# A change to a kernel

A Trainium2 kernel in raw Bass. Each change is traced through the code before it is run; then its result is given, and at the end why.

## The inputs

From the reference program:

~~~python
D_MODEL = 2048
BATCH = 1
SEQ = 256
DEPTH = 1
CHUNK = 64
Q_BLOCK = 128
ROPE_THETA = 10000.0
EPS = 1e-6
NEG = -1e30
A_HEADS = 8
A_QK_DIM = 64
A_V_DIM = 2 * A_QK_DIM
A_WIDTH = A_HEADS * A_V_DIM
B_HEADS = 16
B_KV_HEADS = 4
B_HEAD_DIM = 64
B_WIDTH = B_HEADS * B_HEAD_DIM
B_KV_WIDTH = B_KV_HEADS * B_HEAD_DIM
WINDOW = 128
WINDOW_CHUNKS = WINDOW // CHUNK
D_FF = 5632
CONV_WIDTH = 3
IN_SIZES = (A_HEADS * 2 * A_QK_DIM, A_HEADS * 2 * A_QK_DIM, A_WIDTH,
            B_WIDTH, B_KV_WIDTH, B_KV_WIDTH, D_MODEL, D_MODEL)
IN_WIDTH = sum(IN_SIZES)
N_MOD = 6
kernel_name = "hybrid_diffattn_swa_convffn_block"
_drawn_inputs = setup_inputs
def setup_inputs(seed: int = 0) -> dict:
    key = jax.random.key(seed)
    ks = jax.random.split(key, 24)
    L, D = DEPTH, D_MODEL
    f32 = jnp.float32
    def nrm(k, shape, s):
        return jax.random.normal(k, shape, f32) * s
    return {
        "x": nrm(ks[0], (BATCH, SEQ, D), 1.0),
        "c": nrm(ks[1], (BATCH, D), 1.0),
        "w_mod": nrm(ks[2], (L, D, N_MOD * D), 0.5 * D ** -0.5),
        "b_mod": nrm(ks[3], (L, N_MOD * D), 0.01),
        "g_pre_mix": 1.0 + nrm(ks[4], (L, D), 0.05),
        "g_post_mix": 1.0 + nrm(ks[5], (L, D), 0.05),
        "w_in": nrm(ks[6], (L, D, IN_WIDTH), D ** -0.5),
        "lambda_q1": nrm(ks[7], (L, A_QK_DIM), 0.1),
        "lambda_k1": nrm(ks[8], (L, A_QK_DIM), 0.1),
        "lambda_q2": nrm(ks[9], (L, A_QK_DIM), 0.1),
        "lambda_k2": nrm(ks[10], (L, A_QK_DIM), 0.1),
        "g_subln": 1.0 + nrm(ks[11], (L, A_V_DIM), 0.05),
        "w_proj_a": nrm(ks[12], (L, A_WIDTH, D), A_WIDTH ** -0.5),
        "w_proj_b": nrm(ks[13], (L, B_WIDTH, D), B_WIDTH ** -0.5),
        "sinks": nrm(ks[14], (L, B_HEADS), 0.5),
        "w_o": nrm(ks[15], (L, D, D), D ** -0.5),
        "g_pre_ffn": 1.0 + nrm(ks[16], (L, D), 0.05),
        "g_post_ffn": 1.0 + nrm(ks[17], (L, D), 0.05),
        "w_up": nrm(ks[18], (L, D, 2 * D_FF), D ** -0.5),
        "conv_w": nrm(ks[19], (L, CONV_WIDTH, 2 * D_FF), CONV_WIDTH ** -0.5),
        "conv_b": nrm(ks[20], (L, 2 * D_FF), 0.01),
        "w_down": nrm(ks[21], (L, D_FF, D), D_FF ** -0.5),
    }
def setup_inputs(seed=0):
    import zlib
    import numpy as np
    out = dict(_drawn_inputs(seed))
    spreads = {}
    factors = {'b_mod': 3.306,
     'g_pre_mix': 3.949,
     'g_post_mix': 3.579,
     'lambda_q1': 46.32,
     'lambda_k1': 64.0,
     'lambda_q2': 32.69,
     'lambda_k2': 50.164,
     'g_subln': 3.69,
     'sinks': 64.0,
     'g_pre_ffn': 2.965,
     'g_post_ffn': 4.076,
     'conv_b': 8.0}
    for name, (base, spread) in spreads.items():
        noise = np.random.default_rng([zlib.crc32(name.encode()), seed]).standard_normal(out[name].shape)
        drawn = base * np.exp(spread * noise) if base else spread * noise
        out[name] = __import__('jax').numpy.asarray(drawn.astype(out[name].dtype))
    for name, factor in factors.items():
        out[name] = (out[name] * factor).astype(out[name].dtype)
    return out
~~~

## The kernel

This version passes the check below. Parts that the changes do not touch are left out, as marked.

~~~python
from contextlib import ExitStack
import numpy as np
import concourse.bass as bass
from concourse import mybir
from concourse.bass import ds
ALU = mybir.AluOpType
ACT = mybir.ActivationFunctionType
AX = mybir.AxisListType
F32 = mybir.dt.float32
F32R = mybir.dt.float32r
BF16 = mybir.dt.bfloat16
P = 128
D = 2048
S = 256
# ... lines 15 to 19 left out
QA, KA, VA, QB, KB, VB, GA, GB = 0, 1024, 2048, 3072, 4096, 4352, 4608, 6656
# ... lines 21 to 33 left out
RAW = 4
HL = 2
NBLK = 4
W_K2048, W_K1024, W_DOWN = 8, 4, KF // 2
MU = 256
MU_A = 512
# ... lines 40 to 47 stand in the diff
E_AT, PT_AT, STAGE_AT = 0, 1536, 2688
Y_AT, YF_AT = 768, 1536
VEC_AT, LAM_AT = 1536, 2304
XN_AT, NORM_AT, SQ_AT = 512, 1536, 2688
CONV_AT, GELU_AT, U_AT, Z_AT, ZSQ_AT = 0, 1024, 1536, 1536, 2560
SCRATCH = 3712
class Tally:
    def __init__(self, sem):
        self.sem, self.k, self.step = sem, 0, None
# ... lines 57 to 67 left out
def build(nc, x, c, w_mod, b_mod, g_pre_mix, g_post_mix, w_in, lq1, lk1, lq2, lk2, g_subln,
          w_proj_a, w_proj_b, sinks, w_o, g_pre_ffn, g_post_ffn, w_up, conv_w, conv_b, w_down,
          identity_in, cos_in, sin_in, mask_q_in, mask_k_in, out):
    with ExitStack() as ctx:
        def sb(name, shape, dt=F32):
            return ctx.enter_context(nc.sbuf_tensor(name, shape, dt))
        def sem(name):
            return ctx.enter_context(nc.semaphore(name))
        raw = sb("raw", [P, RAW, 1024])
        w_hi = sb("w_hi", [P, HL, 2, 512], F32R)
        w_lo = sb("w_lo", [P, HL, 2, 512], F32R)
# ... lines 79 to 92 left out
        acc = sb("acc", [P, 2, MU])
# ... lines 94 to 102 left out
        def at(name, offset, shape, dt=F32):
            return nc.alloc_sbuf_tensor_at(name, shape, dt, offset=base + offset)
        KB1 = 1024
        x_tok = at("x_tok", 0, [P, NT, D])
        rot = at("rot", 0, [P, 26, S])
        sig = at("sig", 0, [P, 2 * KD, S])
        q_raw = at("q_raw", 32 * KB1, [P, 26, S])
        y_ab = at("y_ab", 32 * KB1, [P, 16, 2 * S], F32R)
        y_t = at("y_t", 32 * KB1, [P, KD, S])
        v_tok = at("v_tok", 64 * KB1, [P, NT, 1280])
        mask_f = at("mask_f", 64 * KB1, [2, 128 + 768])
        qk = at("qk", 74 * KB1, [P, 26, S])
        k_dup = at("k_dup", 100 * KB1, [P, B_KV_HEADS, S])
# ... lines 116 to 122 stand in the diff
        psum = ctx.enter_context(nc.psum_tensor("psum", [P, 8, 512], F32))
        def scr(off, *shape):
            n = int(np.prod(shape))
            v = scratch[:, off:off + n]
            if len(shape) == 2:
                v = v.rearrange("p (a b) -> p a b", a=shape[0])
            return v
        cos_t, sin_t = scr(0, S), scr(S, S)
# ... lines 131 to 137 stand in the diff
        block_done = sem("block_done")
        block_free = sem("block_free")
        mac_step = sem("mac_step")
        acc_joined = sem("acc_joined")
        mod_summed = sem("mod_summed")
        mod_kept = sem("mod_kept")
        s_vec, s_x, s_const, s_att_in = sem("s_vec"), sem("s_x"), sem("s_const"), sem("s_att_in")
        s_ones, s_c = sem("s_ones"), sem("s_c")
        s_vec_tr, s_vec_kept, s_silu, s_sig = sem("s_vec_tr"), sem("s_vec_kept"), sem("s_silu"), sem("s_sig")
        s_xtr, s_xt = sem("s_xtr"), sem("s_xt")
        sq_ready, sq_used = sem("sq_ready"), sem("sq_used")
        s_mean, s_root, s_rstd = sem("s_mean"), sem("s_root"), sem("s_rstd")
        norm_f, norm_hi, h_ready = sem("norm_f"), sem("norm_hi"), sem("h_ready")
        v_chain = sem("v_chain")
        s_lam_in, s_lam = sem("s_lam_in"), sem("s_lam")
        qk_cos, rot_done, rope_done, dup_done, staged = (sem("qk_cos"), sem("rot_done"), sem("rope_done"),
                                                         sem("dup_done"), sem("staged"))
        s_scores, s_nmax, s_exp, s_es_in, s_es = sem("s_scores"), sem("s_nmax"), sem("s_exp"), sem("s_es_in"), sem("s_es")
        s_comb, s_ptr, s_pt, s_pv = sem("s_comb"), sem("s_ptr"), sem("s_pt"), sem("s_pv")
        s_ssq, s_split, s_sqrt, s_y, s_ytr, y_ready = (sem("s_ssq"), sem("s_split"), sem("s_sqrt"), sem("s_y"),
                                                       sem("s_ytr"), sem("y_ready"))
        sq_joined = sem("sq_joined")
        summed = sem("summed")
        s_gate, merged = sem("s_gate"), sem("merged")
        conv_step, s_gelu, act_step, act_ready = sem("conv_step"), sem("s_gelu"), sem("act_step"), sem("act_ready")
        z_ready, z_tr, z_kept = sem("z_ready"), sem("z_tr"), sem("z_kept")
# ... lines 164 to 170 stand in the diff
                  ("down", 2, 44, 2, "W" * 44, 0)]
# ... lines 172 to 180 stand in the diff
            pos[name] = dict(w=w, g=g, r=r, m=m, its=its, ws=ws, gs=gs, pat=pat, us=us, used=w - g)
            w, g, r, m = w + its * ws, g + its * gs, r + its * len(pat), m + its * us
        UNITS = m
        assert (UNITS + MU_SHIFT) * MU == N_MOD * D
        def spots(pat):
            return [p for p, kind in enumerate(pat) if kind == "W"] + [len(pat), len(pat) + 1]
        def per_token(v):
# ... lines 188 to 193 stand in the diff
        mod_v = w_mod[0].rearrange("(q k p) n -> q p k n", p=P, k=4)
        mod_a = w_mod[0].rearrange("(q k p) n -> q p k n", p=P, k=2)
        in_v = w_in[0].rearrange("(q k p) n -> q p k n", p=P, k=2)
        pa_v = w_proj_a[0].rearrange("(q k p) n -> q p k n", p=P, k=2)
        pb_v = w_proj_b[0].rearrange("(q k p) n -> q p k n", p=P, k=2)
        wo_v = w_o[0].rearrange("(q k p) n -> q p k n", p=P, k=2)
        up_v = w_up[0].rearrange("(q k p) n -> q p k n", p=P, k=2)
# ... lines 201 to 206 stand in the diff
        def raw_m(j):
            return raw[:, j].rearrange("p (k n) -> p k n", k=4)
        @block.sync
        def _(sp):
            def slot_free(st, i, p, before=None):
                q, n = pos[st], i
                if p < RAW and before:
                    q = pos[before]
                    n = q["its"]
                back = len(q["pat"]) if p < RAW else 0
                seen = q["pat"][:p - RAW + 1 + back]
                us, ws = (q["us"], q["ws"]) if back else (0, 0)
                if seen[-1] == "M":
                    sp.wait_ge(mac_step, 16 * (q["m"] - us) + 16 * q["us"] * n + 4 * seen.count("M"))
                else:
                    sp.wait_ge(lo_ready, CREDIT + q["w"] - ws + q["ws"] * n + seen.count("W"))
            def load_m(m, quarter, j):
                sp.dma_start(raw_m(j), mod_v[quarter][:, :, ds(MU * (m + MU_SHIFT), MU)]).then_inc(landed[j], 32)
            def stage(st, i, sources, before=None):
                q = pos[st]
                for p, kind in enumerate(q["pat"]):
                    slot_free(st, i, p, before)
                    k = q["pat"][:p].count(kind)
                    if kind == "M":
                        load_m(q["m"] + q["us"] * i + k // 4, k % 4, p % RAW)
                        continue
                    parts = sources(i, k)
                    for n, part in enumerate(parts):
                        dst = raw_w(p % RAW) if len(parts) == 1 else raw_w(p % RAW)[:, :, 256 * n:256 * n + 256]
                        sp.dma_start(dst, part).then_inc(landed[p % RAW], 32 // len(parts))
# ... lines 237 to 243 stand in the diff
                load_a(0, k, k % RAW_A)
            def load_next(i, first):
                for p, kind in enumerate(WITH_NEXT):
# ... lines 247 to 272 stand in the diff
                stage("gate", i, cols(in_v, GA))
            with loop(sp, 4) as i:
                stage("proj", i, lambda i, n: [(pa_v if n < 4 else pb_v)[n % 4][:, :, ds(512 * i, 512)]])
            with loop(sp, 4) as i:
                stage("wo", i, cols(wo_v, 0))
            def up(first):
                return lambda i, n: [up_v[n][:, :, ds(256 * (i + first), 256)],
                                     up_v[n][:, :, ds(D_FF + 256 * (i + first), 256)]]
            stage("up0", 0, up(0))
# ... lines 282 to 286 left out
            with loop(sp, 2) as i:
                stage("down", i, lambda i, n: [dn_v[n % W_DOWN][:, :, ds(1024 * i + 512 * (n // W_DOWN), 512)]])
            for t in range(NT):
                for half in range(2):
                    sp.wait_ge(s_fin, 2 * t + half + 1)
                    sp.dma_start(out[0].rearrange("(t p) d -> t p d", p=P)[t][:, 1024 * half:1024 * half + 1024],
                                 z_tok[:, t, 1024 * half:1024 * half + 1024]).then_inc(s_out, 16)
            sp.wait_ge(s_out, 32 * NT)
        @block.gpsimd
# ... lines 296 to 302 stand in the diff
                pool.tensor_tensor(xn[:, 2 * j:2 * j + 2, :], xt[:, 2 * j:2 * j + 2, :], per_token(rstd), ALU.mult).then_inc(s_xn, 1)
            def rest_h(i):
                for k in range(2):
                    pool.wait_ge(norm_hi, 2 * i + k + 1)
# ... lines 307 to 333 stand in the diff
            for src in (0, 64):
                for dst in (0, 64):
                    pool.dma_start(k_dup[dst:dst + 64].rearrange("p (a b) s -> p a b s", b=2)[:, :, src // 64, :],
                                   qk[src:src + 64, 24:26, :]).then_inc(dup_done, 16)
            pool.wait_ge(rope_done, 13)
            pool.wait_ge(dup_done, 64)
            with loop(pool, 4) as i:
                for half in range(2):
                    h = 2 * i + half
                    pool.wait_ge(s_scores, ONE + 2 * h)
# ... lines 344 to 348 left out
            with loop(pool, 4) as i:
                a, b, m = scr(0, 4, S), scr(1024, 4, S), scr(2048, 4, S)
                hi = h_hl[:, ds(4 * i, 4), 0:S]
                for grp, v in enumerate((a, b)):
                    pool.wait_ge(s_gate, 2 * i + grp + 1)
                    pool.wait_ge(block_free, NBLK + 4 * (pos["proj"]["g"] + grp) + 8 * i + 4)
                    pool.tensor_tensor(v, v, sig[:, ds(16 * grp + 4 * i, 4), :], ALU.mult).then_inc(merged, 1)
# ... lines 356 to 367 left out
            with loop(pool, 3) as i:
                pool.wait_ge(block_free, NBLK + 4 * pos["wo"]["g"] + 4 * i + 4)
                join_squares(SQ_AT, 2 * i + 1)
            pool.wait_ge(s_rstd, 2)
            for n, j in enumerate(range(X_DVE, KD // 2)):
                yv, xv = y_t[:, 2 * j:2 * j + 2, :], xt[:, 2 * j:2 * j + 2, :]
                pool.tensor_tensor(yv, yv, per_token(rstd), ALU.mult).then_inc(x_pool, 1)
# ... lines 375 to 380 left out
            with loop(pool, KF // 2) as i:
# ... lines 382 to 385 left out
                pool.tensor_tensor(f, f, v, ALU.mult).then_inc(act_step, 1)
# ... lines 387 to 394 left out
        def _(act):
# ... lines 396 to 411 left out
            for k, v in enumerate((lq1, lk1, lq2, lk2)):
                act.dma_start(lam_rows[:, k, :], v.partition_broadcast(P) if v.shape[0] != 1 else v.broadcast_to([P, 64])).then_inc(s_att_in, 16)
            act.dma_start(sink[:, :], sinks.broadcast_to([P, B_HEADS])).then_inc(s_att_in, 16)
# ... lines 415 to 418 left out
            for q in range(8):
                act.wait_ge(s_xtr, q + 1)
                act.activation(xt[:, 2 * q:2 * q + 2, :].rearrange("p a s -> p (a s)"), psum[:, q % 4, :],
                               ACT.Copy).then_inc(s_xt, 1)
# ... lines 423 to 442 left out
            def keep_mod(m, at=None, blocks=2):
                act.wait_ge(mod_summed, m + 3)
                for b in range(blocks):
                    col = ds((2 * (m + MU_SHIFT) if at is None else at) + b, 1)
                    last = act.activation(mod_t[:, col], psum[:, 4, b:b + 1], ACT.Identity, bias=bmod_t[:, col])
                last.then_inc(mod_kept, 1)
# ... lines 449 to 451 left out
            def h_a(i, between):
                act.wait_ge(mod_kept, ONE + 2 * i + 2)
# ... lines 454 to 461 left out
                           2 * i + k, k)
                    if k == 0:
                        between()
            def blk(st, i, grp, b):
# ... lines 466 to 483 stand in the diff
                act.wait_ge(landed[0], 32 * (pos["in3"]["r"] // RAW + 1))
# ... lines 485 to 497 stand in the diff
            keep_a(0, 1)
            act.wait_ge(s_lam_in, 1)
            h_a(0, lambda: round_next(0, 0))
            act.activation(lam[:, 2:4], lam[:, 0:2], ACT.Exp).then_inc(s_lam, 1)
            with loop(act, CHUNKS - 1, 1) as i:
                with_next(i, lambda: round_next(i, 0))
            with_next(CHUNKS - 1, round_in3)
            def round_w(st, i, t):
# ... lines 506 to 508 left out
                act.wait_ge(landed[p % RAW], 32 * (q["r"] // RAW + p // RAW + 1) + 32 * (len(q["pat"]) // RAW) * i)
                grp, s = divmod(t, per)
                if s == 1:
                    act.wait_ge(block_done, ONE + 4 * (q["g"] + grp) + 4 * q["gs"] * i)
                else:
                    act.wait_ge(slot_used, q["used"] + (q["ws"] - q["gs"]) * i + grp * (per - 1) + max(s - 1, 0))
                act.activation(w_hi[:, t % HL], raw_w(p % RAW), ACT.Copy).then_inc(hi_ready, 1)
            def group(st, i, evacuate, grp=0, last=False, first=2, mid=None):
                q = pos[st]
                per = q["ws"] // q["gs"]
                for t in range(grp * per + first, grp * per + per):
                    round_w(st, i, t)
                    if mid and t == grp * per + 2:
                        mid()
                if not last:
                    round_w(st, i, grp * per + per)
                for b in range(NBLK):
                    evacuate(b)
                if not last:
# ... lines 528 to 546 stand in the diff
                act.activation(dst, psum[:, b, 0:256], ACT.Copy).then_inc(block_free, 1)
            group("kv", 0, take_kv)
            with loop(act, 2) as i:
                def take_va(b):
                    if b < NT:
                        blk("va", i, 0, b)
                        act.activation(v_tok[:, b, ds(512 * i, 512)], psum[:, b, :], ACT.Copy).then_inc(block_free, 1 if b == 0 else 3)
                group("va", i, take_va)
            act.wait_ge(rope_done, 13)
            with loop(act, 8) as i:
                round_w("gate", i, 2)
                for pair in range(2):
                    act.wait_ge(s_nmax, 2 * i + pair + 1)
                    for qt in range(NT):
                        lo, n = (0, 128) if qt == 0 else (128, 256)
                        for j in range(2):
                            col = 4 * pair + 2 * qt + j
# ... lines 564 to 574 left out
                for k in range(3):
                    act.wait_ge(s_ptr, 3 * i + k + 1)
                    act.activation(scr(PT_AT, 3, 384)[:, k], psum[:, 4 + k, 0:384], ACT.Copy).then_inc(s_pt, 1)
# ... lines 578 to 590 left out
                for b in range(NBLK):
                    blk("gate", i, 0, b)
                    act.activation(sig[:, ds(4 * i + b, 1), :].rearrange("p a s -> p (a s)"), psum[:, b, 0:S],
                                   ACT.Copy).then_inc(block_free, 1)
                round_w("gate", i, 9)
                keep_mod(pos["gate"]["m"] + i)
            act.wait_ge(block_free, NBLK + 4 * pos["proj"]["g"])
            with loop(act, 4) as i:
                for grp in range(2):
                    def take_proj(b):
# ... lines 601 to 603 left out
                        act.activation(scr(1024 * grp, 4, S)[:, b], psum[:, b, 0:S], ACT.Copy).then_inc(block_free, 1)
# ... lines 605 to 646 left out
            def up(st, i, first, t0=2):
                n = pos[st]["g"] - pos["up0"]["g"]
                def take_u(b):
                    if b == 0:
                        act.wait_ge(act_ready, ONE + n + i)
# ... lines 652 to 654 left out
                    act.activation(scr(CONV_AT, 4, S)[:, b], psum[:, b, 0:S], ACT.Identity,
                                   scale=conv_t[:, 2, ds(ch, 1)], bias=conv_t[:, 3, ds(ch, 1)]).then_inc(block_free, 1)
# ... lines 657 to 664 left out
            def take_z(i, grp, b):
                n = 2 * i + grp
                blk("down", i, grp, b)
                if b == 0:
                    act.wait_ge(z_tr, ONE + n)
                act.activation(scr(Z_AT, 4, S)[:, b], psum[:, b, 0:S], ACT.Copy, scale=gain[:, 3, ds(4 * n + b, 1)])
                act.activation(scr(ZSQ_AT, 4, S)[:, b], psum[:, b, 0:S], ACT.Square).then_inc(block_free, 1)
# ... lines 672 to 679 left out
        def _(dve):
# ... lines 681 to 693 left out
            def mac(m, kt, w_rows, a, spare):
                scalar = silu_c[:, kt:kt + 1]
                if kt == 0:
                    dve.wait_ge(mod_summed, m + spare)
                if kt < 2:
                    dve.tensor_scalar(a[:, kt], w_rows, scalar, None, ALU.mult).then_inc(mac_step, 1)
                else:
                    dve.wait_ge(mac_step, 16 * m + kt - 1)
                    dve.scalar_tensor_tensor(a[:, kt % 2], w_rows, scalar, a[:, kt % 2],
                                             ALU.mult, ALU.add).then_inc(mac_step, 1)
            def mean(n):
                dve.tensor_scalar(rstd[:, :], psum[:, 5, 0:S], 1.0 / D, EPS, ALU.mult, ALU.add).then_inc(s_mean, 1)
                dve.wait_ge(s_root, n + 1)
# ... lines 707 to 713 stand in the diff
                eighth(0, k, k % RAW_A, 32 * (k // RAW_A + 1))
            dve.wait_ge(s_vec_tr, 2)
            mean(0)
            dve.wait_ge(s_vec_tr, 3)
# ... lines 718 to 721 left out
            dve.tensor_scalar(g_sub[:, :], vec_t[:, 80:81], 1.0 - LAMBDA_INIT, None, ALU.mult)
            for k in range(STATS_AT, 16):
                eighth(0, k, k % RAW_A, 32 * (k // RAW_A + 1))
            dve.wait_ge(s_att_in, 16 * 5)
            link(dve.tensor_tensor(lam_rows[:, 0:4:2, :], lam_rows[:, 0:4:2, :], lam_rows[:, 1:4:2, :], ALU.mult))
            dve.tensor_reduce(lam[:, 0:2], lam_rows[:, 0:4:2, :], AX.X, ALU.add).then_inc(s_lam_in, 1)
            dve.tensor_scalar(neg_sink[:, :], sink[:, :], -1.0, None, ALU.mult)
            dve.wait_ge(s_const, 64)
# ... lines 730 to 746 stand in the diff
                dve.tensor_tensor(w_lo[:, t % HL], raw_w(spots(q["pat"])[t] % RAW), w_hi[:, t % HL].bitcast(F32),
                                  ALU.subtract).then_inc(lo_ready, 1)
            def unit(st, i, k):
# ... lines 750 to 756 stand in the diff
                    dve.wait_ge(mac_step, 16 * (q["m"] + i + k // 4) + 16)
                    dve.tensor_tensor(a[:, 0], a[:, 0], a[:, 1], ALU.add).then_inc(acc_joined, 1)
            def weights(st, i, first, last, after=None):
                us = pos[st]["us"]
                for t in range(first, last + 1):
                    if us and t % 2 == 0:
                        unit(st, i, 4 * (us - 1) + t // 2 - 1)
                    rest_w(st, i, t)
                    if after:
                        after(t)
            for t in range(HL):
                dve.wait_ge(hi_ready, pos["in3"]["w"] + t + 1)
                dve.tensor_tensor(w_lo[:, t], raw_w(t), w_hi[:, t].bitcast(F32), ALU.subtract).then_inc(lo_ready, 1)
# ... lines 770 to 788 stand in the diff
                if t not in times:
                    return
# ... lines 791 to 804 stand in the diff
                weights("gate", i, 2, 2)
                for pair in range(2):
                    dve.wait_ge(s_scores, ONE + 2 * i + pair + 1)
                    for qt in range(NT):
# ... lines 809 to 813 left out
                    if pair == 0:
                        dve.tensor_scalar(small[:, NB:NB + 4], small[:, NMAX:NMAX + 4], SCALE, None, ALU.mult).then_inc(s_nmax, 1)
# ... lines 816 to 852 left out
                dve.tensor_scalar(small[:, SPL + 2:SPL + 4], small[:, SS + 2:SS + 4], 1.0 / A_V_DIM, 2.0 ** -40,
                                  ALU.mult, ALU.max).then_inc(s_split, 1)
# ... lines 855 to 863 left out
                for qt in range(NT):
                    o = 256 * qt
                    dve.tensor_scalar(y[:, qt, 0:128], psum[:, 7, o:o + 128], small[:, RR + qt:RR + qt + 1], None, ALU.mult)
                    for k in range(2):
                        lo = 128 + 64 * k
                        col = REC + 4 + 2 * qt + k
# ... lines 870 to 976 left out
        def _(pe):
# ... lines 978 to 1008 left out
            def mod_sum(m, a=acc):
                pe.wait_ge(acc_joined, m - A_UNITS + 1)
                pe.wait_ge(mod_kept, ONE + m)
                for b in range(MU // P):
                    last = pe.matmul(psum[:, 4, b:b + 1], a[:, 0, 128 * b:128 * b + 128], ones[:, 0:1], start=True, stop=True)
                last.then_inc(mod_summed, 1)
            def mod_sum_a(i, part):
                m = 2 * i + part
                pe.wait_ge(mac_step, 16 * m + 16)
                pe.wait_ge(mod_kept, ONE + m)
                for b in range(MU_A // P):
                    for k in range(2):
                        last = pe.matmul(psum[:, 4, b:b + 1], acc_a[:, part, k, 128 * b:128 * b + 128], ones[:, 0:1],
                                         start=(k == 0), stop=(k == 1))
                last.then_inc(mod_summed, 1)
            mod_sum_a(0, 0)
            mod_sum_a(0, 1)
            def slot_wait(sem_, st, i, s, credit=0):
                q = pos[st]
                pe.wait_ge(sem_, credit + q["w"] + q["ws"] * i + s + 1)
            def features(st, i, rhs, banks=range(NBLK), slots=W_K2048, grp=0, need=None, after=None, chunk_rows=2):
                q = pos[st]
                g4 = 4 * (q["g"] + grp) + 4 * q["gs"] * i
                for s in range(slots):
                    t = grp * slots + s
                    h = t % HL
                    slot_wait(hi_ready, st, i, t)
                    if need:
                        need(s)
                    def mm(b, k, part):
                        kt = 2 * s + k
                        wv = w_lo if part == 2 else w_hi
                        x_at = S if part == 1 else 0
                        return pe.matmul(psum[:, b, 0:S], wv[:, h, k, 128 * b:128 * b + 128],
                                         rhs(kt)[:, x_at:x_at + S], start=(s == 0 and k == 0 and part == 0),
                                         stop=(s == slots - 1 and k == 1 and part == 2))
                    if s < slots - 1:
                        for b in banks:
                            if s == 0:
                                pe.wait_ge(block_free, g4 + b + 1)
                            for k in range(2):
                                for part in (0, 1):
                                    mm(b, k, part)
                        slot_wait(lo_ready, st, i, t, CREDIT)
                        for b in banks:
                            for k in range(2):
                                last = mm(b, k, 2)
                        last.then_inc(slot_used, 1)
                    else:
                        slot_wait(lo_ready, st, i, t, CREDIT)
                        for b in banks:
                            for k in range(2):
                                for part in (0, 1, 2):
                                    last = mm(b, k, part)
                            last.then_inc(block_done, 1)
                    if after:
                        after(s)
            def h_rows(kt):
                return h_hl[:, kt, :]
            def mod_after(st, i, at=7):
# ... lines 1069 to 1085 stand in the diff
                for s in range(W_K2048):
                    h = s % HL
                    def mm_tokens(t, k, part):
                        kt, x_at = 2 * s + k, (S if part == 1 else 0) + 128 * t
                        wv = w_lo if part == 2 else w_hi
# ... lines 1091 to 1098 left out
                    slot_wait(hi_ready, st, i, s)
                    if s == 0:
                        pe.wait_ge(block_free, g4 + NBLK)
# ... lines 1102 to 1105 left out
                    slot_wait(lo_ready, st, i, s, CREDIT)
                    for n_job, (mm, b) in enumerate(jobs):
                        for k in range(2):
                            last = mm(b, k, 2)
                        if s == 7:
                            last.then_inc(block_done, 1 if kb or n_job == 0 else 3)
                    if s < 7:
                        last.then_inc(slot_used, 1)
# ... lines 1114 to 1130 left out
            def gate_after(i):
                def after(s):
                    if s == 0:
                        pe.wait_ge(staged, i + 1)
                        pe.wait_ge(mod_kept, ONE + pos["gate"]["m"] + i)
                        scores(i, 0)
                        pe.wait_ge(y_ready, ONE + 2 * i)
# ... lines 1138 to 1147 left out
                    elif s == 5:
                        pe.wait_ge(s_pt, 3 * i + 3)
                        for qt in range(NT):
                            for k, (n, col, out_at) in enumerate(((128, i * 128, 0), (64, None, 128), (64, None, 192))):
                                if col is None:
                                    col = 1024 + (i // 2) * 64
# ... lines 1154 to 1185 left out
            for i in range(4):
                def after(s, i=i):
# ... lines 1188 to 1196 left out
            features("up0", 0, h_rows, need=lambda s: pe.wait_ge(h_ready, H_CREDIT + 12 + s + 1),
                     after=lambda s: mod_sum(first_m + 1, acc_a[:, 1, :, 0:MU]) if s == 1 else
# ... lines 1199 to 1228 left out
            def down_after(g):
                def after(s):
# ... lines 1231 to 1245 left out
def constants():
# ... lines 1247 to 1256 left out
    for half in range(2):
        for qt in range(NT):
            qc = 2 * qt + half
            for k in range(128 if qt == 0 else 256):
                kc = k // CHUNK
                col = k if qt == 0 else 128 + k
# ... lines 1263 to 1281 left out
~~~

## The check

Each version is built for the chip and then run in the instruction-level simulator with its race detector on. The run must end, and the outputs must be finite and agree with the reference within bounds. A version can fail by a data race, a semaphore race, a deadlock, NaN or inf, wrong values, a read of memory that it has not written, or a refusal by the build. The simulator fills memory that was never written with NaN and refuses most reads of bytes that still belong to an earlier tile.

## Change 1, to the kernel above

~~~diff
--- before.py
+++ after.py
@@ -40,8 +40,10 @@
 WITH_MOD = "WWMWWMWWMWWM"
 WITH_THREE = "WWMMMMMMMMMWWMWWMWWM"
 PLAIN = "WWWWWWWW"
-WITH_NEXT = "MMW" * 8
-CHUNKS, RAW_A = 4, 8
+PARTS = 6
+WITH_NEXT = "MWMWMWM" * 4
+WITH_LAST = "WWMMWMWMWMWMWMWMWMWMWMWM"
+CHUNKS, RAW_A = 4, 7
 CREDIT = RAW
 H_CREDIT = 2
 ONE = 1
@@ -116,7 +118,7 @@
         acc_a = at("acc_a", 74 * KB1, [P, 2, 2, MU_A])
         xn = at("xn", 82 * KB1, [P, KD, S])
         part_sum = at("part_sum", 16 * KB1, [P, 2, 4, S])
-        raw_more = [at(f"raw_more{k}", o * KB1, [P, 1024]) for k, o in enumerate((24, 28, 58, 98))]
+        raw_more = [at(f"raw_more{k}", o * KB1, [P, 1024]) for k, o in enumerate((24, 28, 58))]
         act_hl = at("act_hl", 0, [P, KF, 2 * S], F32R)
         x2_tok = nc.alloc_sbuf_tensor_at("x2_tok", [P, NT, D], F32, offset=h_at)
         z_tok = nc.alloc_sbuf_tensor_at("z_tok", [P, NT, D], F32, offset=h_at + 16 * KB1)
@@ -131,7 +133,8 @@
         vec_rows = scr(VEC_AT, 6, P)
         lam_rows = scr(LAM_AT, 4, 64)
         NMAX, NB, SUM, ES, REC, CL, SS, SPL, SQR, RR, WT = 0, 8, 16, 24, 28, 36, 40, 44, 48, 52, 56
-        landed = [sem(f"landed{j}") for j in range(RAW_A)]
+        landed = [sem(f"landed{j}") for j in range(RAW)]
+        landed_a = [sem(f"landed_a{j}") for j in range(RAW_A)]
         hi_ready = sem("hi_ready")
         lo_ready = sem("lo_ready")
         slot_used = sem("slot_used")
@@ -164,7 +167,7 @@
         s_x2tr, s_x2 = sem("s_x2tr"), sem("s_x2")
         s_fin, s_out = sem("s_fin"), sem("s_out")
         s_clamp, s_gain, s_xn, x_dve, x_pool = sem("s_clamp"), sem("s_gain"), sem("s_xn"), sem("x_dve"), sem("x_pool")
-        STAGES = [("in3", 1, 8, 4, WITH_MOD, 1), ("qb", 2, 8, 1, WITH_MOD, 1), ("kv", 1, 8, 1, WITH_MOD, 1),
+        STAGES = [("in3", 1, 2 * PARTS, PARTS, WITH_LAST, 3), ("kv", 1, 8, 1, WITH_MOD, 1),
                   ("va", 2, 8, 1, WITH_MOD, 1), ("gate", 8, 8, 1, WITH_MOD, 1), ("proj", 4, 8, 2, WITH_MOD, 1),
                   ("wo", 4, 8, 1, WITH_MOD, 1), ("up0", 1, 8, 1, WITH_THREE, 3), ("upm", 7, 8, 1, WITH_MOD, 1),
                   ("up", 14, 8, 1, PLAIN, 0),
@@ -172,9 +175,8 @@
         A_UNITS = 2 * D // MU_A
         MU_SHIFT = 2 * D // MU - A_UNITS
         pos = {}
-        pos["in"] = dict(w=0, g=0, its=CHUNKS - 1, ws=8, gs=4, pat=WITH_NEXT, us=0, used=0)
-        w, g = 8 * (CHUNKS - 1), 4 * (CHUNKS - 1)
-        r = (16 + (CHUNKS - 1) * len(WITH_NEXT)) // RAW_A * RAW
+        pos["in"] = dict(w=0, g=0, its=CHUNKS - 1, ws=2 * PARTS, gs=PARTS, pat=WITH_NEXT, us=0, used=0)
+        w, g, r = 2 * PARTS * (CHUNKS - 1), PARTS * (CHUNKS - 1), 0
         m = A_UNITS
         for name, its, ws, gs, pat, us in STAGES:
             assert r % RAW == 0 and len(pat) % RAW == 0
@@ -188,6 +190,8 @@
             return v[:, :].rearrange("p (a s) -> p a s", a=1).broadcast_to([P, 2, S])
         def norm_f32(k):
             return scr(NORM_AT, 2, 512)[:, k].rearrange("p (a s) -> p a s", a=2)
+        def next_spot(n):
+            return [p for p, kind in enumerate(WITH_NEXT) if kind == "W"][n]
         block = ctx.enter_context(nc.Block())
         def loop(e, end, first=0):
             return e.Fori(first, end)
@@ -201,6 +205,7 @@
         dn_v = w_down[0].rearrange("(q k p) n -> q p k n", p=P, k=2)
         def raw_w(j):
             return raw[:, j].rearrange("p (k n) -> p k n", k=2)
+        PART_COLS = [QA, QA + 512, KA, KA + 512, QB, QB + 512]
         def raw_a(j):
             v = raw[:, j] if j < RAW else raw_more[j - RAW][:, :]
             return v.rearrange("p (k n) -> p k n", k=2)
@@ -237,7 +242,7 @@
             def cols(view, first):
                 return lambda i, n: [view[n][:, :, ds(first + 512 * i, 512)]]
             def load_a(i, k, j):
-                sp.dma_start(raw_a(j), mod_a[k % 8][:, :, ds(D * (k // 8) + MU_A * i, MU_A)]).then_inc(landed[j], 32)
+                sp.dma_start(raw_a(j), mod_a[k % 8][:, :, ds(D * (k // 8) + MU_A * i, MU_A)]).then_inc(landed_a[j], 32)
             for k in range(16):
                 if k >= RAW_A:
                     sp.wait_ge(mac_step, 2 * (k - RAW_A + 1))
@@ -247,26 +252,25 @@
                     back = p - RAW_A + (0 if p >= RAW_A else len(WITH_NEXT))
                     mods, ws = WITH_NEXT[:back + 1].count("M"), WITH_NEXT[:back + 1].count("W")
                     if p < RAW_A and first:
-                        sp.wait_ge(mac_step, 2 * (8 + p + 1))
+                        sp.wait_ge(mac_step, 2 * (16 - RAW_A + p + 1))
                     elif WITH_NEXT[back] == "M":
                         sp.wait_ge(mac_step, 32 * i - (32 if p < RAW_A else 0) + 2 * mods)
                     else:
-                        sp.wait_ge(lo_ready, CREDIT + 8 * i - (16 if p < RAW_A else 8) + ws)
-                    n, j = WITH_NEXT[:p].count(kind), p % RAW_A
+                        sp.wait_ge(lo_ready, CREDIT + 2 * PARTS * (i - (2 if p < RAW_A else 1)) + ws)
+                    n, j = WITH_NEXT[:p].count(kind), (16 + p) % RAW_A
                     if kind == "M":
                         load_a(i, n, j)
                     else:
                         src = w_in[0].rearrange("(c k p) n -> c p k n", p=P, k=4)[ds(i - 1, 1)].rearrange("c p k n -> p (c k) n")
-                        sp.dma_start(raw_a(j), src[:, 2 * (n % 2):2 * (n % 2) + 2, 512 * (n // 2):512 * (n // 2) + 512]).then_inc(landed[j], 32)
+                        col = PART_COLS[n // 2]
+                        sp.dma_start(raw_a(j), src[:, 2 * (n % 2):2 * (n % 2) + 2, col:col + 512]).then_inc(landed_a[j], 32)
             load_next(1, True)
             with loop(sp, CHUNKS, 2) as i:
                 load_next(i, False)
             sp.wait_ge(mac_step, 16 * A_UNITS)
             sp.wait_ge(lo_ready, CREDIT + pos["in3"]["w"])
-            stage("in3", 0, lambda i, n: [in_v[6 + n % 2][:, :, 512 * (n // 2):512 * (n // 2) + 512]])
-            with loop(sp, 2) as i:
-                stage("qb", i, cols(in_v, QB))
-            stage("kv", 0, cols(in_v, KB))
+            stage("in3", 0, lambda i, n: [in_v[6 + n % 2][:, :, PART_COLS[n // 2]:PART_COLS[n // 2] + 512]])
+            stage("kv", 0, cols(in_v, KB), before="in3")
             with loop(sp, 2) as i:
                 stage("va", i, cols(in_v, VA))
             with loop(sp, 8) as i:
@@ -296,7 +300,7 @@
         def _(pool):
             pool.memset(ones[:, :], 1.0).then_inc(s_ones, 1)
             pool.wait_ge(s_xtr, 8)
-            for g in range(4):
+            for g in range(PARTS):
                 pool.memset(q_raw[:, 4 * g:4 * g + 4, :], 0.0).then_inc(summed, 1)
             pool.wait_ge(s_rstd, 1)
             for j in range(KD // 2):
@@ -307,27 +311,24 @@
                     pool.tensor_tensor(h_hl[:, ds(4 * i + 2 * k, 2), S:2 * S], norm_f32(k),
                                        h_hl[:, ds(4 * i + 2 * k, 2), 0:S].bitcast(F32), ALU.subtract).then_inc(h_ready, 1)
             def add_part(chunk, g):
-                pool.wait_ge(block_free, NBLK + 16 * chunk + 4 * g + 4)
-                pool.wait_ge(summed, 4 * chunk + g + 1)
+                pool.wait_ge(block_free, NBLK + 4 * PARTS * chunk + 4 * g + 4)
+                pool.wait_ge(summed, PARTS * chunk + g + 1)
                 v = q_raw[:, 4 * g:4 * g + 4, :]
                 pool.tensor_tensor(v, v, part_sum[:, g % 2], ALU.add).then_inc(summed, 1)
             rest_h(0)
             with loop(pool, CHUNKS, 1) as i:
-                for g in range(4):
+                for g in range(PARTS):
                     add_part(i - 1, g)
                 rest_h(i)
-            for g in range(4):
+            for g in range(PARTS):
                 add_part(CHUNKS - 1, g)
             def swap(first, n, group):
                 for a, b in ((0, 32), (32, 0), (64, 96), (96, 64)):
                     pool.dma_start(rot[a:a + 32, ds(first, n), :], q_raw[b:b + 32, ds(first, n), :]).then_inc(rot_done, 16)
                 pool.wait_ge(rot_done, 64 * group + 64)
-            pool.wait_ge(summed, 4 + 4 * CHUNKS)
-            with loop(pool, 4) as i:
+            pool.wait_ge(summed, PARTS * (1 + CHUNKS))
+            with loop(pool, PARTS) as i:
                 swap(4 * i, 4, i)
-            with loop(pool, 2) as i:
-                pool.wait_ge(block_free, NBLK + 4 * pos["qb"]["g"] + 4 * i + 4)
-                swap(16 + 4 * i, 4, i + 4)
             pool.wait_ge(block_free, NBLK + 4 * pos["kv"]["g"] + 4)
             swap(24, 2, 6)
             pool.wait_ge(rope_done, KB_PIECE + 1)
@@ -466,18 +467,18 @@
                 q = pos[st]
                 act.wait_ge(block_done, ONE + 4 * (q["g"] + grp) + 4 * q["gs"] * i + b + 1)
             def take_part(st, chunk, i, g):
-                act.wait_ge(summed, 4 * chunk + g + 3)
+                act.wait_ge(summed, PARTS * chunk + g + PARTS - 1)
                 for b in range(NBLK):
                     blk(st, i, g, b)
                     act.activation(part_sum[:, g % 2, b], psum[:, b, 0:S], ACT.Copy).then_inc(block_free, 1)
             def round_next(prev, n):
                 g, s = divmod(n, 2)
                 if s == 0 and g:
-                    act.wait_ge(slot_used, 4 * prev + g)
+                    act.wait_ge(slot_used, PARTS * prev + g)
                 else:
-                    act.wait_ge(block_done, ONE + 16 * prev + 4 * g)
-                p = 3 * n + 2
-                act.wait_ge(landed[p % RAW_A], 32 * (2 + p // RAW_A + 1) + 96 * prev)
+                    act.wait_ge(block_done, ONE + 4 * PARTS * prev + 4 * g)
+                p = 16 + next_spot(n)
+                act.wait_ge(landed_a[p % RAW_A], 32 * (p // RAW_A + 1) + 32 * (len(WITH_NEXT) // RAW_A) * prev)
                 act.activation(w_hi[:, s], raw_a(p % RAW_A), ACT.Copy).then_inc(hi_ready, 1)
             def round_in3():
                 act.wait_ge(block_done, ONE + 4 * pos["in3"]["g"])
@@ -485,13 +486,13 @@
                 act.activation(w_hi[:, 0], raw_w(0), ACT.Copy).then_inc(hi_ready, 1)
             def with_next(i, between):
                 prev = i - 1
-                for n in range(1, 8):
+                for n in range(1, 2 * PARTS):
                     round_next(prev, n)
                     if n % 2 == 0:
                         take_part("in", prev, prev, n // 2 - 1)
-                    if n == 5:
+                    if n == 9:
                         keep_a(i, 0)
-                take_part("in", prev, prev, 3)
+                take_part("in", prev, prev, PARTS - 1)
                 keep_a(i, 1)
                 h_a(i, between)
             keep_a(0, 0)
@@ -528,19 +529,12 @@
                     round_w(st, i, grp * per + per + 1)
                 if q["us"] and grp == q["gs"] - 1:
                     keep_mod(q["m"] + i + q["us"] - 1)
-            def raw_q(st, i, first):
-                def evacuate(b):
-                    blk(st, i, 0, b)
-                    act.activation(q_raw[:, ds(4 * i + first + b, 1), :].rearrange("p a s -> p (a s)"), psum[:, b, 0:S],
-                                   ACT.Copy).then_inc(block_free, 1)
-                group(st, i, evacuate)
             act.wait_ge(landed[1], 32 * (pos["in3"]["r"] // RAW + 1))
             act.activation(w_hi[:, 1], raw_w(1), ACT.Copy).then_inc(hi_ready, 1)
-            for g in range(4):
-                act_take = lambda b: take_part("in3", CHUNKS - 1, 0, g) if b == 0 else None
-                group("in3", 0, act_take, g)
-            with loop(act, 2) as i:
-                raw_q("qb", i, 16)
+            for g in range(PARTS):
+                group("in3", 0, lambda b: take_part("in3", CHUNKS - 1, 0, g) if b == 0 else None, g)
+                if g in (1, 3):
+                    keep_mod(pos["in3"]["m"] + g // 2)
             def take_kv(b):
                 blk("kv", 0, 0, b)
                 dst = v_tok[:, b, 1024:1280] if b < 2 else q_raw[:, 24 + b - 2, :]
@@ -707,7 +701,7 @@
                 dve.reciprocal(rstd[:, :], rstd[:, :]).then_inc(s_rstd, 1)
                 dve.wait_ge(s_rstd, n + 1)
             def eighth(i, k, j, landed_at):
-                dve.wait_ge(landed[j], landed_at)
+                dve.wait_ge(landed_a[j], landed_at)
                 for n in range(2):
                     mac(2 * i + k // 8, 2 * (k % 8) + n, raw_a(j)[:, n], acc_a[:, k // 8], 1)
             for k in range(STATS_AT):
@@ -730,17 +724,17 @@
             dve.tensor_copy(mask_q[:, :], mask_f[:, 0:128])
             dve.tensor_copy(mask_k[:, :, :].rearrange("p a b -> p (a b)"), mask_f[:, 128:896])
             def rest_next(i, n):
-                dve.wait_ge(hi_ready, 8 * i - 8 + n + 1)
-                dve.tensor_tensor(w_lo[:, n % HL], raw_a((3 * n + 2) % RAW_A), w_hi[:, n % HL].bitcast(F32),
+                dve.wait_ge(hi_ready, 2 * PARTS * (i - 1) + n + 1)
+                dve.tensor_tensor(w_lo[:, n % HL], raw_a((16 + next_spot(n)) % RAW_A), w_hi[:, n % HL].bitcast(F32),
                                   ALU.subtract).then_inc(lo_ready, 1)
             with loop(dve, CHUNKS, 1) as i:
-                for n in range(8):
-                    for k in (2 * n, 2 * n + 1):
-                        p = 3 * n + k % 2
-                        eighth(i, k, p % RAW_A, 32 * (2 + p // RAW_A + 1 - 3) + 96 * i)
-                    if n:
+                for p, kind in enumerate(WITH_NEXT):
+                    n, q = WITH_NEXT[:p].count(kind), 16 + p
+                    if kind == "M":
+                        eighth(i, n, q % RAW_A, 32 * (q // RAW_A + 1) + 32 * (len(WITH_NEXT) // RAW_A) * (i - 1))
+                    elif n:
                         rest_next(i, n - 1)
-                rest_next(i, 7)
+                rest_next(i, 2 * PARTS - 1)
             def rest_w(st, i, t):
                 q = pos[st]
                 dve.wait_ge(hi_ready, q["w"] + q["ws"] * i + t + 1)
@@ -750,7 +744,10 @@
                 q = pos[st]
                 p = [p for p, kind in enumerate(q["pat"]) if kind == "M"][k]
                 dve.wait_ge(landed[p % RAW], 32 * (q["r"] // RAW + p // RAW + 1) + 32 * (len(q["pat"]) // RAW) * i)
-                a, spare = (acc, 2) if q["us"] == 1 else (acc_a[:, k // 4, :, 0:MU], 2 - k // 4) if k < 8 else (acc, 0)
+                if st == "in3":
+                    a, spare = ((acc, 0), (acc_a[:, 0, :, 0:MU], 0), (acc, 1))[k // 4]
+                else:
+                    a, spare = (acc, 2) if q["us"] == 1 else (acc_a[:, k // 4, :, 0:MU], 2 - k // 4) if k < 8 else (acc, 0)
                 for n in range(4):
                     mac(q["m"] + i + k // 4, 4 * (k % 4) + n, raw_m(p % RAW)[:, n], a, spare)
                 if k % 4 == 3:
@@ -770,19 +767,16 @@
             dve.wait_ge(s_lam, 1)
             link(dve.tensor_tensor(lam[:, 4:5], lam[:, 3:4], lam[:, 2:3], ALU.subtract))
             link(dve.tensor_scalar(lam[:, 4:5], lam[:, 4:5], LAMBDA_INIT, None, ALU.subtract))
-            weights("in3", 0, 2, 9)
+            for t in range(2, 2 * PARTS + 2):
+                if t <= 2 * PARTS:
+                    for k in ((0, 1) if t == 2 else (t - 1,)):
+                        unit("in3", 0, k)
+                rest_w("in3", 0, t)
             cos_b = cos_t.rearrange("p (a s) -> p a s", a=1)
             sin_b = sin_t.rearrange("p (a s) -> p a s", a=1)
-            def times_cos(st, i, first):
-                dve.wait_ge(block_free, NBLK + 4 * (pos[st]["g"] + 1) + 4 * i)
-                dve.tensor_tensor(qk[:, ds(4 * i + first, 4), :], q_raw[:, ds(4 * i + first, 4), :],
-                                  cos_b.broadcast_to([P, 4, S]), ALU.mult).then_inc(qk_cos, 1)
-            with loop(dve, 2) as i:
-                weights("qb", i, 2, 9)
-                times_cos("qb", i, 16)
-                dve.wait_ge(summed, 4 + 4 * CHUNKS)
-                dve.tensor_tensor(qk[:, ds(8 * i, 8), :], q_raw[:, ds(8 * i, 8), :], cos_b.broadcast_to([P, 8, S]), ALU.mult).then_inc(qk_cos, 2)
-            dve.wait_ge(qk_cos, 6)
+            def times_cos(first, n):
+                dve.tensor_tensor(qk[:, first:first + n, :], q_raw[:, first:first + n, :],
+                                  cos_b.broadcast_to([P, n, S]), ALU.mult).then_inc(qk_cos, 1)
             pieces = [0, 2, 4, 6, 8, 10, 24, 12, 14, 16, 18, 20, 22]
             assert pieces.index(24) == KB_PIECE
             def rope(times, first, t):
@@ -791,14 +785,23 @@
                 n = first + times.index(t)
                 b = pieces[n]
                 dve.wait_ge(rot_done, 64 * 7 if b == 24 else 64 * (b // 4 + 1))
+                dve.wait_ge(qk_cos, (1, 2, 4, 3)[b // 8])
                 link(dve.tensor_tensor(rot[:, b:b + 2, :], rot[:, b:b + 2, :], sin_b.broadcast_to([P, 2, S]), ALU.mult))
                 dve.tensor_tensor(qk[:, b:b + 2, :], qk[:, b:b + 2, :], rot[:, b:b + 2, :], ALU.add).then_inc(rope_done, 1)
-            weights("kv", 0, 2, 9, lambda t: rope((3, 5, 7, 8, 9), 0, t))
+            def in_kv(t):
+                if t in (2, 3):
+                    dve.wait_ge(summed, PARTS * (1 + CHUNKS))
+                    times_cos(8 * (t - 2), 8)
+                rope((5, 7, 9), 0, t)
+            def in_va(t):
+                if t == 2:
+                    times_cos(16, 8)
+                rope((3, 5, 7, 9), 3, t)
+            weights("kv", 0, 2, 9, in_kv)
             dve.wait_ge(block_free, NBLK + 4 * (pos["kv"]["g"] + 1))
-            dve.tensor_tensor(qk[:, 24:26, :], q_raw[:, 24:26, :], cos_b.broadcast_to([P, 2, S]), ALU.mult).then_inc(qk_cos, 1)
-            dve.wait_ge(qk_cos, 7)
-            weights("va", 0, 2, 9, lambda t: rope((3, 5, 7, 9), 5, t))
-            weights("va", 1, 2, 9, lambda t: rope((3, 4, 5, 6), 9, t))
+            times_cos(24, 2)
+            weights("va", 0, 2, 9, in_va)
+            weights("va", 1, 2, 9, lambda t: rope((2, 3, 4, 5, 6, 7), 7, t))
             LINKS = 13
             with loop(dve, 8) as i:
                 chain.enter(i, LINKS)
@@ -1069,17 +1072,19 @@
                 return lambda s: mod_sum(pos[st]["m"] + i) if s == at else None
             with loop(pe, CHUNKS, 1) as i:
                 prev = i - 1
-                for g in range(4):
+                for g in range(PARTS):
                     features("in", prev, lambda kt: h_hl[:, ds(4 * prev + kt, 1), :].rearrange("p a s -> p (a s)"), slots=2, grp=g,
                              need=lambda s: pe.wait_ge(h_ready, H_CREDIT + 2 * prev + s + 1))
-                    if g % 2:
-                        mod_sum_a(i, g // 2)
-            for g in range(4):
+                    if g in (3, 5):
+                        mod_sum_a(i, g // 2 - 1)
+            for g in range(PARTS):
                 features("in3", 0, lambda kt: h_rows(12 + kt), slots=2, grp=g,
                          need=lambda s: pe.wait_ge(h_ready, H_CREDIT + 6 + s + 1))
-            mod_sum(pos["in3"]["m"])
-            with loop(pe, 2) as i:
-                features("qb", i, h_rows, after=mod_after("qb", i))
+                if g == 1:
+                    mod_sum(pos["in3"]["m"])
+                elif g == 3:
+                    mod_sum(pos["in3"]["m"] + 1, acc_a[:, 0, :, 0:MU])
+            mod_sum(pos["in3"]["m"] + 2)
             def tokens(st, i, col0, n, kb=False):
                 q = pos[st]
                 g4 = 4 * q["g"] + 4 * i
~~~

### Trace

1. Hunks in order.
- Constants: `PARTS = 6`; new `WITH_NEXT` (28 characters) and `WITH_LAST` (24); `RAW_A` 8→7.
- `raw_more` loses its 98 KB entry.
- `landed` is split into 4 `landed` and 7 `landed_a`.
- `STAGES`: "in3" takes 12 W slots, 6 groups and 3 mod units; "qb" goes. `pos["in"]` and `r` restart.
- `next_spot`, `PART_COLS` are added.
- SP: `load_a`, `load_next`, stages in3 and kv.
- Pool: six memsets, six `add_part`, six swaps.
- ACT: `take_part`, `round_next`, `with_next`, in3 groups, `keep_mod` twice more.
- DVE: `eighth`, `rest_next`, `unit`, the in3 loop, `times_cos`, rope placement.
- PE: six groups per chunk, `mod_sum_a` after g 3 and 5, three `mod_sum` in in3.

2. Patterns. "MWMWMWM"*4 has 16 M and 12 W. `WITH_LAST` has W at 0, 1, 4, 6, …, 22 (12) and M at 2, 3, 5, …, 23 (12, that is 3 units of 4). Both 24 and 12 are multiples of RAW, so the assert holds. Mod units: in3 3 + qb 0 replaces 1 + 2, so `UNITS` and every later `m` stay.

3. Ring of 7. Does loader position match consumer position? The loader uses `(16 + p) % RAW_A`; `round_next` uses `p = 16 + next_spot(n)`, DVE `q = 16 + p`. 28/7 = 4 laps per iteration, and waits are `32*(q//7+1) + 128*(i-1)`. For i=1, p=0: q=16, slot 2, wait 96, the third load there (2, 9, 16). They agree.

4. Slot reuse. First trip, p<7: load 16+p replaces load 9+p, needing mac_step 2*(10+p), which is `2 * (16 - RAW_A + p + 1)`. For i=2, p=1: back=22, a W, ws=10; `CREDIT + 12*(2-2) + 10`, the tenth W of iteration 1. For i=3, p=8: back=1, ws=1; CREDIT+24+1, right. M at p<7: `32*i - 32 + 2*mods`, base 32 for i=2. Right. A lo increment follows the hi wait, so ACT's read is also over.

5. Hand-over to in3. `sp.wait_ge(mac_step, 16 * A_UNITS)` is 128 and lo_ready is CREDIT+36, so raw slots 0–3 are all consumed before in3 loads. The in3 slot_free values for p<4 (p=0: 4+24+11=39; p=3: 80+48=128) do not exceed those. `landed` starts at zero with r=0, so `landed[0]` 32 is right.

6. In3 to kv. `before="in3"` takes the other pattern: p=0 sees `pat[:21]`, a W, with wait CREDIT+36+11. That is the W at position 20, slot 0. p=3 sees pat[23], M: 16*5+48+48=176=16*8+48. Correct. spots 24 and 25 give raw 0 and 1, landed 32*7; in3 has put 6 loads in each slot, so the seventh is kv's.

7. Weight slots. pos["in3"]: w=36, g=18, used=18. ACT t=2 waits slot_used 19, the first s=0 of in3 (six per chunk before). t=3 waits block_done ONE+4*19. t=12 waits 24, t=13 ONE+4*24. kv used=48−24=24. These follow.

8. Chunk phase deadlock? ACT with n=1…11 takes group n//2−1 at even n and `keep_a(i,0)` at n=9. PE's `mod_sum_a(i,0)` comes after g=3, which needs hi and lo 6 and 7. DVE has eighth 7 at p=13 and rest 7 at the W n=8. None waits for keep_a. `mod_sum_a(i,1)` needs M 15 at p=27; DVE reaches it after rest 10, which needs hi 10 only, and round 10 needs slot_used 6*prev+5. No cycle.

9. part_sum halves. `summed >= 6*chunk+g+5`: memsets give 6, and the add two groups back brings 6+(6c+g−2)+1. Six is even, so parity carries over chunks. `add_part` waits 6c+g+1, the same rows of the previous chunk (or memset g+1). block_free NBLK+24c+4g+4 is the group's four banks. q_raw rows 16–23 are now cleared early at 48–56 KB; the printed `at` list puts x_tok at 0–16, part_sum at 16–24, raw_more at 24–32 and 58–62, acc_a at 74, xn at 82–98. Nothing live overlaps.

10. In3 units. keep_mod waits m+3, so mod_summed carries a credit of 2. Unit 8 uses acc, spare 0: acc has no earlier accumulation. Unit 9 uses `acc_a[:, 0]`, waits 9, that is through unit 6, the last user of that half. Unit 10 uses acc again, waits 11, through unit 8. kv's unit 11 waits 13, through unit 10. Each reuse is ordered after PE's read.

11. Can these hang? DVE order is M0 M1 W2 M2 W3 M3 …, equal to the pattern's load order. `mod_sum(8)` after g=1 needs acc_joined 1, from k=3 at t=4; before it DVE needs hi 2 and 3 from ACT's g=0. ACT's keep_mod(8) follows t=4,5. k=8 at t=9 needs that sum; available. `mod_sum(9)` needs k=7 at t=8, after rest 7, hi 7 from g=2. `mod_sum(10)` needs k=11 at t=12, after rest 11, hi 11 from g=4. ACT's g=5 rounds 12, takes the part, rounds 13, then its built-in keep_mod(10). Bank 4 is guarded by mod_kept ONE+m, and keeps run 8, 9, 10. Progress everywhere.

12. acc_a against qk rows 0–7 (both at 74 KB): could `times_cos(0, 8)` overwrite unit 9's accumulator before PE reads it? DVE waits summed 30, the add for in3 group 5, which needs block_free, hence block_done of a matmul issued after `mod_sum(9)`. The TensorE page says matmuls complete in program order. xn's readers lead through h_ready into the same chain.

13. Swaps. Pool waits summed 30, then moves rows 0–23 in six groups, rot_done 64 each with a wait between, so no shared-count ambiguity; kv is group 6, 448. rot rows 16–23 lie on part_sum, whose adds are covered by that wait; rows 24–25 lie on raw_more[0], finished before kv's block_free.

14. Rope. qk_cos counts: rows 0–7 →1, 8–15 →2, 24–25 →3, 16–23 →4; the tuple `(1, 2, 4, 3)[b // 8]` agrees. Pieces: kv 0,2,4; va0 6,8,10,24; va1 12…22: 3+4+6=13. times_cos(16) precedes in va0 t=2; times_cos(24) follows the kv block_free wait. RAW on qk is held by the qk_cos wait, on rot by rot_done and `link`.

15. Values. In3 sources use in_v 6 and 7 (rows 12–15), columns `PART_COLS[n // 2]`; QB lands in q_raw 16–23, as qb's did. Three semaphores are added; the full total cannot be formed from the print. Left-out lines could name "qb", which is not shown.

16. Forecast: no fault found. The riskiest access is qk over the reused acc_a half, closed by `dve.wait_ge(summed, PARTS * (1 + CHUNKS))`. A pass is expected.

Verdict before the run: it passes the check (chance of passing: 88 in 100).

### Result

The version passed the check.

## Why change 1 passed

A near version deadlocked:

~~~text
DeadlockException: Deadlock detected!
simulate(): machine quiescent with 8 timeline(s) still parked — deadlock:
  Core 0: SP waits for DVE, DVE waits for ACT, ACT waits for SP.
  The program has branches, so an instruction said to be still to come may never run.
  Core 0: SP is stuck at I-404 (DMACopy, kernel.py:229): lo_ready (Sem112) is 41 and must be >= 42. DVE I-4304 (TensorTensor, kernel.py:760) would add 1, but DVE is stuck at it; 170 more instructions would add to it.
[cut]
~~~

From that version to this one:

~~~diff
--- before.py
+++ after.py
@@ -530,4 +530,10 @@
                 if q["us"] and grp == q["gs"] - 1:
                     keep_mod(q["m"] + i + q["us"] - 1)
+            act.wait_ge(landed[1], 32 * (pos["in3"]["r"] // RAW + 1))
+            act.activation(w_hi[:, 1], raw_w(1), ACT.Copy).then_inc(hi_ready, 1)
+            for g in range(PARTS):
+                group("in3", 0, lambda b: take_part("in3", CHUNKS - 1, 0, g) if b == 0 else None, g)
+                if g in (1, 3):
+                    keep_mod(pos["in3"]["m"] + g // 2)
             def take_kv(b):
                 blk("kv", 0, 0, b)
~~~

The easiest place to break is the hand-over into the new six-group in3 stage. DVE's `w_lo` subtraction for slot 1 waits on `hi_ready`, which ACT supplies through `act.wait_ge(landed[1], ...)` and `act.activation(w_hi[:, 1], raw_w(1), ACT.Copy).then_inc(hi_ready, 1)`. The loop `for g in range(PARTS)` then rounds the remaining in3 slots, takes the partial sums and keeps the mod units.

The near version lacks exactly these lines. With CREDIT 4 and in3's `w` 36, `lo_ready` 41 means that one in3 slot, the one fed by `round_in3`, was finished. The DMACopy that SP holds needs 42. By `slot_free` that is likely in3's load p=5, because `pat[:2]` is "WW", giving 4 + 36 + 2. DVE is parked at the TensorTensor that would add 1, since nobody wrote `w_hi` slot 1. ACT, having skipped in3, likely waits for kv's weights to land, and SP cannot load them before in3's. That is the printed cycle of SP, DVE and ACT.

The rule comes from the code: every wait needs an increment that its own engine order still lets happen. With the block present, the `hi_ready`, `block_free`, `summed` and `mod_kept` counts all advance, and the run ended. The simulator's pass settles nothing about the chip.

The trace in hindsight. The forecast was right. Step 11, with the slot counts of step 7, decided it by walking ACT's six in3 groups against DVE and PE; the near version shows what their absence does.

Step 8 is false in "None waits for keep_a". `mod_sum_a` has `pe.wait_ge(mod_kept, ONE + m)`, and for part 1, m = 2i+1, the wait needs `mod_kept` 2i+2, which `keep_a(i, 0)` likely supplies (its body is left out). No cycle follows, because up to that keep ACT likely needs nothing of PE past `mod_sum_a(i, 0)`.

Steps 7 and 11 lean partly on left-out lines of `round_w`. The result settles step 15's doubt about "qb" in unseen lines, and whether the build accepts the three added semaphores.

To carry over. When a stage is given more groups and its ring is split, follow each weight slot through load, rounding, subtraction and matmul, and check that every engine still has its part before the next stage's waits.
